# A change to a kernel

A Trainium2 kernel in Tile. Each change is traced through the code before it is run; then its result is given, and at the end why.

## The inputs

From the reference program:

~~~python
D_MODEL = 1024
BATCH = 1
SEQ = 512
DEPTH = 1
PLE_DIM = 256
CONV_WIDTH = 1024
CONV_K = 3
N_HEADS = 4
QK_DIM = 1024
V_DIM = 2048
DK = QK_DIM // N_HEADS
DV = V_DIM // N_HEADS
CHUNK = 64
EPS = 1e-6
SPLIT_SIZES = (CONV_WIDTH, CONV_WIDTH, CONV_WIDTH, CONV_WIDTH,
               QK_DIM, QK_DIM, V_DIM, V_DIM, V_DIM, N_HEADS, N_HEADS,
               D_MODEL, D_MODEL)
N_IN = sum(SPLIT_SIZES)
SPLIT_POINTS = tuple(int(s) for s in np.cumsum(SPLIT_SIZES)[:-1])
kernel_name = "hybrid_shortconv_mlstm_gated_merge"
_drawn_inputs = setup_inputs
def setup_inputs(seed: int = 0) -> dict:
    key = jax.random.key(seed)
    ks = jax.random.split(key, 16)
    nrm = jax.random.normal
    f32 = jnp.float32
    x = nrm(ks[0], (BATCH, SEQ, D_MODEL), f32)
    p = nrm(ks[1], (DEPTH, BATCH, SEQ, PLE_DIM), f32)
    g_mix = 1.0 + 0.02 * nrm(ks[2], (DEPTH, D_MODEL), f32)
    w_in = nrm(ks[3], (DEPTH, D_MODEL, N_IN), f32) * D_MODEL ** -0.5
    conv_w = nrm(ks[4], (DEPTH, CONV_K, CONV_WIDTH), f32) * CONV_K ** -0.5
    conv_b = 0.02 * nrm(ks[5], (DEPTH, CONV_WIDTH), f32)
    w_a_out = nrm(ks[6], (DEPTH, CONV_WIDTH, D_MODEL), f32) * CONV_WIDTH ** -0.5
    gb_noise = 0.1 * nrm(ks[7], (DEPTH, 2 * N_HEADS), f32)
    f_offset = jnp.concatenate([jnp.zeros((N_HEADS,), f32), jnp.linspace(3.0, 6.0, N_HEADS, dtype=f32)])
    b_gates = gb_noise + f_offset
    g_head = 1.0 + 0.02 * nrm(ks[8], (DEPTH, V_DIM), f32)
    w_b_out = nrm(ks[9], (DEPTH, V_DIM, D_MODEL), f32) * V_DIM ** -0.5
    w_o = nrm(ks[10], (DEPTH, D_MODEL, D_MODEL), f32) * D_MODEL ** -0.5
    g_ple = 1.0 + 0.02 * nrm(ks[11], (DEPTH, D_MODEL), f32)
    w_ple_gate = nrm(ks[12], (DEPTH, D_MODEL, D_MODEL), f32) * D_MODEL ** -0.5
    w_ple = nrm(ks[13], (DEPTH, PLE_DIM, D_MODEL), f32) * PLE_DIM ** -0.5
    g_final = 1.0 + 0.02 * nrm(ks[14], (D_MODEL,), f32)
    return {"x": x, "p": p, "g_mix": g_mix, "w_in": w_in, "conv_w": conv_w,
            "conv_b": conv_b, "w_a_out": w_a_out, "b_gates": b_gates,
            "g_head": g_head, "w_b_out": w_b_out, "w_o": w_o, "g_ple": g_ple,
            "w_ple_gate": w_ple_gate, "w_ple": w_ple, "g_final": g_final}
def setup_inputs(seed=0):
    import zlib
    import numpy as np
    out = dict(_drawn_inputs(seed))
    spreads = {}
    factors = {'g_mix': 4.185,
     'conv_b': 44.696,
     'g_head': 64.0,
     'g_ple': 64.0,
     'g_final': 8.251,
     'p': 8.0,
     'w_ple_gate': 8.0,
     'w_ple': 8.0}
    for name, (base, spread) in spreads.items():
        noise = np.random.default_rng([zlib.crc32(name.encode()), seed]).standard_normal(out[name].shape)
        drawn = base * np.exp(spread * noise) if base else spread * noise
        out[name] = __import__('jax').numpy.asarray(drawn.astype(out[name].dtype))
    for name, factor in factors.items():
        out[name] = (out[name] * factor).astype(out[name].dtype)
    return out
~~~

## The kernel

This version passes the check below. Parts that the changes do not touch are left out, as marked.

~~~python
from collections import deque
from contextlib import ExitStack
import concourse.bass as bass
import concourse.tile as tile
from concourse import mybir
from concourse.masks import make_identity
from concourse._compat import with_exitstack
F32 = mybir.dt.float32
F32R = mybir.dt.float32r
AF = mybir.ActivationFunctionType
ALU = mybir.AluOpType
P = 128
S = 512
NT = S // P
D = 1024
KT = D // P
PLE = 256
NH = 4
DK = 256
DV = 512
EPS = 1e-6
NEG = -1e30
LOW = 2.0 ** -32
XA, BA, CA, ZA = 0, 1024, 2048, 3072
Q, K, V, O, ZB = 4096, 5120, 6144, 8192, 10240
IG, GA, GB = 12288, 12296, 13320
HC = 4
HH = HC // 2
CW = 512
NRAW = 4
@with_exitstack
def hybrid_block(ctx, tc, x, p, g_mix, w_in, conv_w, conv_b, w_a_out, b_gates, g_head,
# ... lines 33 to 35 left out
    ET = mybir.EngineType
    ctx.enter_context(tc.manual_schedule(engines={ET.PE, ET.Activation, ET.DVE, ET.Pool}))
    const = ctx.enter_context(tc.tile_pool(name="const", bufs=1))
    wraw = ctx.enter_context(tc.tile_pool(name="wraw", bufs=NRAW))
    wsplit = ctx.enter_context(tc.tile_pool(name="wsplit", bufs=2))
    ps_mm = ctx.enter_context(tc.tile_pool(name="ps_mm", bufs=4, space=bass.MemoryType.PSUM))
    ps_x = ctx.enter_context(tc.tile_pool(name="ps_x", bufs=4, space=bass.MemoryType.PSUM))
    dram = ctx.enter_context(tc.tile_pool(name="dram", bufs=1, space=bass.MemoryType.DRAM))
    def open_pool(name, bufs=1, **kw):
        c = tc.tile_pool(name=name, bufs=bufs, reuse_waits="tile", **kw)
        return c, c.__enter__()
    def close(*cs):
        for c in cs:
            c.__exit__(None, None, None)
# ... lines 50 to 56 left out
    H2 = S // 2
    def chunk(view, k0, pieces):
        got, pos = [], 0
        for c, n in pieces:
            got.append((view[:, k0:k0 + HC, c:c + n], slice(0, HC), slice(pos, pos + n)))
            pos += n
        chunks.append(got)
        return len(chunks) - 1
    def block(view, pieces, halves=(0, HC)):
        for k0 in halves:
            operands.append((chunk(view, k0, pieces), []))
    def pair(view, p1, p2, on_dve=0):
        where = ((p1, 0), (p1, HC), (p2, HC), (p2, 0)) if on_dve == 2 else ((p1, 0), (p1, HC), (p2, 0), (p2, HC))
        b11, b21, b12, b22 = (chunk(view, k, p) for p, k in where)
        if on_dve == 2:
            b12, b22 = b22, b12
        e2, e3 = (dve if on_dve >= n else None for n in (2, 1))
        t3 = [(b12, b22, e3)]
        operands.extend([(b11, [(b11, b12, None)]), (b21, [] if e3 else t3), (b11, [(b11, b22, e2)]),
                         (b22, t3 if e3 else []), (b11, [(b11, b21, e2)]), (b12, []), (b11, [])])
# ... lines 77 to 111 left out
    for i, (r, add) in enumerate(operands):
        last_use[r] = i
        for to, c, eng in add:
# ... lines 115 to 119 left out
    def load_raw(between=None):
        i = state["raw"]
        state["raw"] += 1
        raws[i] = spare[i] if i in spare else wraw.tile([P, HC, CW], F32, name=f"wraw{i}", tag="wraw")
        for src, ks, cs in chunks[i]:
            nc.sync.dma_start(raws[i][:, ks, cs], src)
            if between:
                between = between()
        if i in begun:
            active.append(begin_sum(i))
    def add_chunk(to, c, ks):
        for src, _, cs in chunks[c]:
            nc.gpsimd.dma_start(raws[to][:, ks, cs], src[:, ks, :], accum_op=ALU.add)
    def begin_sum(i):
        yield
        yield
        for h in range(2):
            add_chunk(i, begun[i], slice(HH * h, HH * h + HH))
    def load_free():
        while state["raw"] < len(chunks):
            i = state["raw"]
            if (spare[i] is None) if i in spare else (sum(c not in spare for c in raws) >= NRAW):
                break
            load_raw()
    def split_tiles(i, h):
        parts = [wsplit.tile([P, HH, CW], F32R, name=f"w{u}{i}{h}", tag=f"w{u}{h}", align_bytes=256)
                 for u in ("hi", "lo")]
        splits.setdefault(i, []).append(parts)
        return raws[operands[i][0]][:, HH * h:HH * h + HH, :], *parts
    def split_half(i, h, e_lo=None):
        t, hi, lo = split_tiles(i, h)
        act.activation(hi, t, AF.Copy)
        (e_lo or dve).tensor_tensor(lo, t, hi.bitcast(F32), ALU.subtract)
        ks = slice(HH * h, HH * h + HH)
        for to, c, eng in operands[i][1]:
            if eng is not None:
                eng.tensor_tensor(raws[to][:, ks, :], raws[to][:, ks, :], raws[c][:, ks, :], ALU.add)
            else:
                add_chunk(to, c, ks)
        if h == 1:
            done(i)
    def done(i):
        for c in [c for c in raws if last_use[c] == i]:
            del raws[c]
        load_free()
    def queue_split():
        i = state["split"]
        if i < len(operands):
            state["split"] = i + 1
            pieces.extend((i, h) for h in range(2))
    def next_operand(follow=True):
        i = state["use"]
        state["use"] += 1
        while pieces:
            split_half(*pieces.popleft())
        if follow:
            queue_split()
        got = splits.pop(i)
        return [[got[kt // HH][u][:, kt % HH, :] for kt in range(HC)] for u in range(2)]
    def tick():
        new = [g for g in fresh if not next(g, True)]
        fresh.clear()
        if pieces:
            split_half(*pieces.popleft())
        active[:] = [g for g in active if not next(g, True)] + new
    def step(*some):
        tick()
        fresh.extend(g for g in some if g is not None)
    def drain():
        while active or fresh:
            tick()
    def mm3(ps, a, b, first, last, **kw):
        pe.matmul(ps, lhsT=a[0], rhs=b[0], start=first, stop=False, **kw)
        pe.matmul(ps, lhsT=a[0], rhs=b[1], start=False, stop=False, **kw)
        pe.matmul(ps, lhsT=a[1], rhs=b[0], start=False, stop=last, **kw)
    def cut(hi, lo, src, scale=None):
        if scale is None:
            act.activation(hi, src, AF.Copy)
            dve.tensor_tensor(lo, src, hi.bitcast(F32), ALU.subtract)
        else:
            act.activation(hi, src, AF.Copy, scale=scale)
            dve.scalar_tensor_tensor(lo, src, scale, hi.bitcast(F32), ALU.mult, ALU.subtract)
    def newton(e, a, r):
        dve.tensor_tensor(e, a, r, ALU.mult)
        dve.tensor_tensor(e, e, r, ALU.mult)
        dve.tensor_scalar(e, e, -0.5, 1.5, ALU.mult, ALU.add)
    ident = const.tile([P, P], F32, name="ident")
    make_identity(nc, ident)
    cmask = const.tile([P, P], F32, name="cmask")
# ... lines 209 to 211 left out
    mhalf = const.tile([P, NT], F32, name="mhalf")
    pool.memset(mhalf, -0.5)
    ones = const.tile([P, 1], F32, name="ones")
    dve.memset(ones, 1.0)
    c158 = const.tile([P, 1], F32, name="c158")
    dve.memset(c158, 1.875)
    ple_d = dram.tile([P, NT, D], F32, name="ple_d")
    mx_d = dram.tile([NH, S], F32, name="mx_d")
    yt_d = [dram.tile([P, 2, HC, H2], F32, name=f"yt_d{h}") for h in range(NH)]
    qk_d = {h: dram.tile([P, 4, S], F32, name=f"qk_d{h}") for h in (1, 3)}
    sg_d = [dram.tile([P, NT, CW], F32, name=f"sg_d{g}") for g in range(4)]
    z_d = {h: dram.tile([P, NT, DV], F32, name=f"z_d{h}") for h in (1, 3)}
    hn_ctx, hnp = open_pool("hn", side="right")
    hn_hi = hnp.tile([P, KT, S], F32R, name="hn_hi", align_bytes=256)
    hn_lo = hnp.tile([P, KT, S], F32R, name="hn_lo", align_bytes=256)
    hn = (hn_hi, hn_lo)
    hs_ctx, hsp = open_pool("hs", side="right")
    hs = {i: [hsp.tile([P, HC, H2], F32R, name=f"hs{i}{u}", align_bytes=256) for u in range(2)] for i in (1, 0, 3, 2)}
    tp_ctx, tp = open_pool("temps")
    def temp(tag, name=None, dt=F32):
        return tp.tile([P, S], dt, name=name or tag, tag=tag, bufs={"c": 3}.get(tag, 2))
    order = ["ma", "mb"]
    def bank(m, tag=None):
        return ps_mm.tile([P, S], F32, name="mm", tag=tag or order[m // 2], bufs=2)
    def block_fm(post=None):
        pss = [None] * 4
        for c in range(2):
            w = next_operand()
            for m in range(4):
                if c == 0:
                    pss[m] = bank(m)
                for kt in range(HC):
                    mm3(pss[m], [u[kt][:, m * P:(m + 1) * P] for u in w], [u[:, c * HC + kt, :] for u in hn],
                        c == 0 and kt == 0, c == 1 and kt == HC - 1)
                step(post(m, pss[m]) if c == 1 else None)
    def strassen(lhs, sink, fm=False, groups=1, place=None, at_once=False):
        acc, bb, cc, sn, sv = ([None, None] for _ in range(5))
        def product(j, banks, tag, task):
            for g in range(groups):
                w = next_operand()
                x = lhs[j * groups + g]
                for i in range(2):
                    if tag and g == 0:
                        banks[i] = bank(i, tag)
                    for f in (range(2) if fm else (0,)):
                        for kt in range(HC):
                            if fm:
                                f0 = (2 * i + f) * P
                                o, a, b = banks[i][:, f * H2:(f + 1) * H2], [u[kt][:, f0:f0 + P] for u in w], [u[:, kt, :] for u in x]
                            else:
                                o, a, b = banks[i], [u[:, kt, i * P:(i + 1) * P] for u in x], [u[kt] for u in w]
# ... lines 263 to 265 left out
        def snap(to, i, tag, src, scale):
            to[i] = temp(tag)
            act.activation(to[i], src, AF.Copy, scale=scale)
        def out(u, v, op, n, t):
            c = place(n, t) if place else temp("c")
            dve.tensor_tensor(c, u, v, op)
            return c
        def t1(i):
            snap(sn, i, "s", acc[i], 1.0)
            yield
        def t2(i):
            c = out(sn[i], bb[i], ALU.add, 0, i)
            yield
            yield from sink(0, i, c)
        def t3(i):
            snap(sv, i, "v", cc[i], 1.0)
            yield
        def t5(i):
            snap(sn, i, "s", acc[i], -1.0)
            c = out(sn[i], cc[i], ALU.subtract, 1, i)
            yield
            yield from sink(1, i, c)
        def t6(i):
            snap(sn, i, "s", acc[i], -1.0)
            c = out(sn[i], sv[i], ALU.subtract, 1, 2 + i)
            if not at_once:
                yield
            yield from sink(1, 2 + i, c)
# ... lines 294 to 302 left out
    def sink_conv(c, zb, ya, last):
# ... lines 304 to 307 left out
        def turned():
            pts = [ps_x.tile([P, S], F32, name="ptu", tag="x") for _ in range(2)]
            for f in range(2):
                for t in range(NT):
                    pe.transpose(pts[f][:, t * P:(t + 1) * P], um[:, t, f * P:(f + 1) * P], ident)
            return pts
        def taps(f, pt):
            for j in (1, 0):
                to = v[:, f, 2 - j:]
                dve.scalar_tensor_tensor(to, pt[:, :S - 2 + j], w[f][j], to, ALU.mult, ALU.add)
        def gated(f):
            dve.tensor_tensor(v[:, f, :], v[:, f, :], g[:, f, :], ALU.mult)
        def high(f):
            act.activation(ya[0][:, c + f, :], v[:, f, :], AF.Copy)
        def rest(f):
            dve.tensor_tensor(ya[1][:, c + f, :], v[:, f, :], ya[0][:, c + f, :].bitcast(F32), ALU.subtract)
        def move(i, on_dve, of=blocks, to=g):
            k, q = divmod(i, P // B)
            src = of[k * B:(k + 1) * B].rearrange("p t (f q a) -> p t f q a", q=P // B, a=B)[:, :, :, q]
            dst = to[q * B:(q + 1) * B].rearrange("p f (t b a) -> p t f b a", t=NT, a=B)[:, :, :, k]
            if on_dve:
                dve.tensor_copy(dst, src)
            else:
                act.activation(dst, src, AF.Copy)
        def first_tap(f, pt):
            act.activation(v[:, f, :], pt, AF.Identity, scale=w[f][2], bias=b[f])
        def after():
            yield
            late = not ya
            if late:
                ya.extend(hp.tile([P, KT, S], F32R, name=f"ya{i}", tag=t, align_bytes=256) for i, t in enumerate(("qk", "vv")))
# ... lines 339 to 341 left out
            else:
                plan = ((2, []), (2, [0]), (2, [1]), (3, []), (3, []), (4, []))
            pts = turned()
            todo = deque(range((P // B) ** 2))
            for i, (n, firsts) in enumerate(plan):
                for f in firsts:
                    first_tap(f, pts[f])
                if i in (4, 5):
                    taps(i - 4, pts[i - 4])
                for _ in range(n):
                    move(todo.popleft(), False)
                yield
            assert not todo
            for some in (gated, high):
                for f in range(2):
                    some(f)
# ... lines 358 to 361 left out
        def after_last():
            yield
            bu = zb[:, :, :H2]
            for t in range(0, NT, 2):
                dve.transpose(bu[:, t:t + 2, :], um[:, t:t + 2, :])
# ... lines 367 to 376 left out
            for f in range(2):
                taps(f, ut[:, f, :])
            for some in (gated, high, rest):
                for f in range(2):
                    some(f)
                yield
        def product_of(t, x, y):
            dve.tensor_tensor(um[:, t, :], x, y, ALU.mult)
            if t == NT - 1:
                active.append(after_last() if last else after())
            yield
        def sink(n, t, src):
            if n == 0:
                if t < 2:
                    dve.tensor_tensor(um[:, t, :], src[:, :H2], src[:, H2:], ALU.mult)
                    return
                x = temp("c", "cx")[:, :H2]
                act.activation(x, src[:, :H2], AF.Copy)
                active.append(product_of(t, x, src[:, H2:]))
                yield
            elif t % 2:
                bs, zs = (zb[:, t - 1:t + 1, i * H2:(i + 1) * H2] for i in range(2))
                z = temp("e", "cz").rearrange("p (t f) -> p t f", t=2)
                act.activation(z, zs, AF.Sigmoid)
                dve.tensor_tensor(bs, bs, zs, ALU.mult)
# ... lines 402 to 405 left out
        return sink
    start_ctx, sp = open_pool("start")
    pin = sp.tile([P, NT, PLE], F32, name="pin", tag="hsf0", align_bytes=256)
    p_v = p[0, 0].rearrange("(t p) c -> p t c", p=P)
    state["raw"] = 1
    raws[0] = wraw.tile([P, HC, CW], F32, name="wraw0", tag="wraw")
    def load_ple(q, queue=nc.sync):
        src, ks, cs = chunks[0][q]
        queue.dma_start(raws[0][:, ks, cs], src)
    for i, queue in enumerate((nc.sync, nc.scalar)):
        queue.dma_start(pin[:, 2 * i:2 * i + 2, :], p_v[:, 2 * i:2 * i + 2, :])
    for q in range(2):
        load_ple(q)
    warm, *ptp = (ps_x.tile([P, S], F32, name="ptp", tag="x") for _ in range(3))
    zeros = [nc.const_aps.tensor(0.0, [P, n], F32).bitcast(F32R) for n in (P, S)]
    for _ in range(8):
        pe.matmul(warm, lhsT=zeros[0], rhs=zeros[1], start=True, stop=True)
    pT = [sp.tile([P, 2, S], F32R, name=f"pT{i}", tag="pT" if i else "hsf1", align_bytes=256) for i in range(2)]
    wg = sp.tile([P, KT, P], F32R, name="wg", align_bytes=256)
    prow = sp.tile([64, P], F32, name="prow")
    wg_raw = sp.tile([P, KT, 2 * NH], F32, name="wg_raw")
    bg = sp.tile([NH, 2], F32, name="bg")
    ss = sp.tile([P, NT], F32, name="ss")
    tmp = [sp.tile([P, NT], F32, name=f"rtmp{i}") for i in range(3)]
    ples = [temp(u, f"ple{i}") for i, u in enumerate("cccessvv")]
    xin = sp.tile([P, NT, D], F32, name="xin", tag="xin")
    hnf = sp.tile([P, KT, S], F32, name="hnf")
    sq = hnf[:, 0:2, :].rearrange("p k s -> p (k s)")
    x_v = x[0].rearrange("(t p) d -> p t d", p=P)
    for t in range(NT):
        nc.sync.dma_start(xin[:, t, :], x_v[:, t, :])
        if t % 2:
            load_ple(2 + t // 2)
    pool.memset(wg.bitcast(F32), 0.0)
    nc.sync.dma_start(prow[0:8, :], g_mix[0].rearrange("(c p) -> c p", p=P))
    nc.sync.dma_start(prow[8:32, :], conv_w[0].rearrange("j (c p) -> (j c) p", p=P))
    nc.sync.dma_start(prow[32:40, :], conv_b[0].rearrange("(c p) -> c p", p=P))
    nc.sync.dma_start(prow[40:56, :], g_head[0].rearrange("(c p) -> c p", p=P))
    nc.sync.dma_start(prow[56:64, :], g_ple[0].rearrange("(c p) -> c p", p=P))
    load_raw()
    nc.sync.dma_start(wg_raw, w_in_v[:, :, IG:IG + 2 * NH])
    nc.sync.dma_start(bg, b_gates[0].rearrange("(g h) -> h g", g=2))
    prm = const.tile([P, 64], F32, name="prm")
    gm = prm[:, 0:8]
    cw = prm[:, 8:32]
    cb = prm[:, 32:40]
    gh = prm[:, 40:56]
    gp = prm[:, 56:64]
    def turn_p(k):
        for t in range(NT):
            pe.transpose(ptp[k][:, t * P:(t + 1) * P], pin[:, t, k * P:(k + 1) * P], ident)
    def square_x(t):
        act.activation(sq, xin[:, t, :], AF.Square, accum_out=ss[:, t:t + 1])
    def power_x(t):
        dve.tensor_scalar(tmp[0][:, t:t + 1], ss[:, t:t + 1], 1.0 / D, EPS, ALU.mult, ALU.add)
        pool.tensor_tensor(tmp[1][:, t:t + 1], tmp[0][:, t:t + 1], mhalf[:, :1], ALU.pow)
    def newton_x(t):
        a, r, e = (u[:, t:t + 1] for u in tmp)
        dve.scalar_tensor_tensor(e, r, a, r, ALU.mult, ALU.mult)
        dve.tensor_scalar(e, e, -0.5, 1.5, ALU.mult, ALU.add)
    def scale_x(t, cs):
        dve.tensor_scalar(xin[:, t, cs], xin[:, t, cs], *(u[:, t:t + 1] for u in tmp[1:]), ALU.mult, ALU.mult)
    def turn_x(k, ts=range(NT), pt=None):
        if pt is None:
            pt = ps_x.tile([P, S], F32, name="pt", tag="x")
        for t in ts:
            pe.transpose(pt[:, t * P:(t + 1) * P], xin[:, t, k * P:(k + 1) * P], ident)
        return pt
    def cut_x(k, pt):
        cut(hn_hi[:, k, :], hn_lo[:, k, :], pt, gm[:, k:k + 1])
    def join_x(k):
        dve.tensor_tensor(hnf[:, k:k + 2, :], hn_hi[:, k:k + 2, :].bitcast(F32), hn_lo[:, k:k + 2, :].bitcast(F32), ALU.add)
    def keep_ple(t, n, on_dve=False):
        u, ps = ples[4 * n + t], pss[n, t]
        if on_dve:
            dve.tensor_copy(u, ps)
        else:
            act.activation(u, ps, AF.Copy)
    for h in range(2):
        split_tiles(0, h)
    def quarter(q):
        hi, lo = (u[:, q % HH, :] for u in splits[0][q // HH])
        return hi, lo, raws[0][:, q, :]
    def high(q):
        hi, _, raw = quarters[q]
        act.activation(hi, raw, AF.Copy)
    def low(hi, lo, src):
        dve.tensor_tensor(lo, src, hi.bitcast(F32), ALU.subtract)
    quarters = [quarter(q) for q in range(4)]
    whi, wlo = ([u[i] for u in quarters] for i in range(2))
    splits.pop(0)
    state["split"] = 2
    state["use"] = 1
    del raws[0]
    pss = {(0, t): bank(t) for t in range(NT)}
    PART = [(0, 0), (1, 0), (0, 1)]
    def ple_pass(n, k, i, ts=range(NT)):
        u, v = PART[i]
        for t in ts:
            pe.matmul(pss[n, t], lhsT=pT[u][:, k, t * P:(t + 1) * P], rhs=(whi, wlo)[v][2 * n + k],
                      start=(k, i) == (0, 0), stop=(k, i) == (1, 2))
    first, second = (0, 1), (2, 3)
    turn_p(0)
    dve.tensor_copy(pT[0][:, 0, :], ptp[0])
    high(0)
    low(pT[0][:, 0, :], pT[1][:, 0, :], ptp[0])
    low(*quarters[0])
    turn_p(1)
    high(1)
    low(*quarters[1])
    cut(pT[0][:, 1, :], pT[1][:, 1, :], ptp[1])
    for t in first:
        square_x(t)
    for i in range(3):
        ple_pass(0, 0, i)
    for t in range(NT):
        for i in range(3):
            ple_pass(0, 1, i, (t,))
    whole, front, back = slice(0, D), slice(0, CW), slice(CW, D)
    power_x(0)
    keep_ple(0, 0, True)
    high(2)
    newton_x(0)
    power_x(1)
    scale_x(0, whole)
    keep_ple(1, 0)
    keep_ple(2, 0)
    low(*quarters[2])
    newton_x(1)
    for cs in (front, back):
        scale_x(1, cs)
    for t in second:
        square_x(t)
    power_x(2)
    dve.tensor_copy(whi[3], quarters[3][2])
    power_x(3)
    keep_ple(3, 0)
    for t in second:
        newton_x(t)
        scale_x(t, front)
    pss.update({(1, t): ps_x.tile([P, S], F32, name="mmp", tag="x") for t in range(NT)})
    for i in range(3):
        ple_pass(1, 0, i)
    pts = [turn_x(k, first, bank(k)) for k in range(HC - 1)]
    pe.transpose(pts[2][:, H2:H2 + 64], prow, ident[:64, :64])
    for i in range(2):
        ple_pass(1, 1, i)
    pts.append(turn_x(HC - 1, first, bank(HC - 1)))
    dve.tensor_copy(prm, pts[2][:, H2:H2 + 64])
    low(*quarters[3])
    split_half(1, 0)
    for k in range(HC):
        turn_x(k, second, pts[k])
    ple_pass(1, 1, 2)
    for k in range(HC):
        if k == HC - 1:
            keep_ple(0, 1)
        cut_x(k, pts[k])
        if k == 1:
            for t in second:
                scale_x(t, back)
    for t in range(1, NT):
        keep_ple(t, 1)
    split_half(1, 1, pool)
    for g in range(2):
        src = wg_raw[:, :, g * NH:(g + 1) * NH]
        dve.tensor_copy(wg[:, :, 32 * g:32 * g + NH], src)
        dve.tensor_tensor(wg[:, :, 64 + 32 * g:64 + 32 * g + NH], src,
                          wg[:, :, 32 * g:32 * g + NH].bitcast(F32), ALU.subtract)
    for n in range(2):
        for t in range(NT):
            nc.sync.dma_start(ple_d[:, t, n * CW:(n + 1) * CW], ples[4 * n + t])
    load_free()
    pss = [bank(m) for m in range(4)]
    state["use"] = 2
    state["split"] = 3
    w = splits.pop(1)
    for h in range(2):
        for m in range(4):
            for kt in range(HH):
                mm3(pss[m], [u[:, kt, m * P:(m + 1) * P] for u in w[h]], [u[:, h * HH + kt, :] for u in hn],
                    h == 0 and kt == 0, False)
            if HC * h + m in range(1, HC + 1):
                k = HC * h + m + HC - 1
                cut_x(k, turn_x(k))
            if h and m % 2:
                split_half(2, m // 2)
            if m % 2:
                join_x(HC * h + m - 1)
    def left():
        a11, a12 = (hnf[:, c * HC:(c + 1) * HC, :H2] for c in range(2))
        a21, a22 = (hnf[:, c * HC:(c + 1) * HC, H2:] for c in range(2))
        hsf = [sp.tile([P, HC, H2], F32, name=f"hsf{i}", tag=f"hsf{i}", align_bytes=256) for i in range(2)]
        yield
# ... lines 600 to 604 left out
        yield
        low = None
        for i, src, scale in ((0, hsf[0], 1.0), (3, a12, 1.0), (1, hsf[1], -1.0), (2, a21, 1.0)):
            act.activation(hs[i][0], src, AF.Copy, scale=scale)
            if low:
                dve.scalar_tensor_tensor(*low)
            low = (hs[i][1], src, scale, hs[i][0].bitcast(F32), ALU.mult, ALU.subtract)
            yield
        dve.scalar_tensor_tensor(*low)
    hq = [[u[:, c * HC:(c + 1) * HC, v * H2:(v + 1) * H2] for u in hn] for c, v in ((0, 0), (1, 0), (1, 1))]
    hn_lhs = [hq[0], hq[1], hs[0], hs[3], hs[1], hs[2], hq[2]]
    def keep_qk(m, ps, wait=None):
        u = temp("eevv"[m], "qk_s")
        act.activation(u, ps, AF.Copy)
        if wait is None:
            nc.gpsimd.dma_start(qk_d[1][:, m, :], u)
        else:
            wait.append(u)
        yield
    B = nc.vector.STREAM_SQUARE_SIZE
    rows32 = sp.tile([B, 8, S], F32, name="rows", tag="xin")
    rows = rows32[:NH]
    turned = sp.tile([B, 14, P], F32, name="turned")
    li, lf, la, u1, off, bcf, ul0f, mxf = (rows[:, i, :] for i in range(8))
    bc, ul0, mx, lfv = (u.rearrange("h (t l) -> h t l", l=P) for u in (bcf, ul0f, mxf, lf))
    PAIR = {(j, t): t * (t + 1) // 2 + j for t in range(NT) for j in range(t + 1)}
    ul = rows[:, 2:5, :].rearrange("h a b -> h (a b)").rearrange("h (n s) -> h n s", s=P)
    mrow = lf
    carry = const.tile([NH, NT], F32, name="carry")
# ... lines 634 to 677 left out
    colsb = const.tile([P, 56], F32, name="colsb")
    enm = const.tile([P, NT, NH], F32, name="enm")
    cols = const.tile([P, 8, NT], F32, name="cols")
    w = next_operand()
    psg = ps_x.tile([P, S], F32, name="psg", tag="x")
    for k in range(KT):
        pe.matmul(psg, lhsT=wg[:, k, :], rhs=hn_hi[:, k, :], start=k == 0, stop=False)
        pe.matmul(psg, lhsT=wg[:, k, :], rhs=hn_lo[:, k, :], start=False, stop=k == KT - 1)
    active.append(gate_rows())
    active.append(left())
# ... lines 688 to 692 left out
    def sink_gate(g):
        def sink(n, t, src):
            sg = temp("e", "sg") if n == 0 and t > 1 else src
            act.activation(sg, src, AF.Sigmoid)
            nc.gpsimd.dma_start(sg_d[g + n][:, t, :], sg)
            yield
        return sink
# ... lines 700 to 703 left out
    POFF = [0, 512, 896, 1152]
    T0 = [0, 128, 256, 384]
    def ptile(u, j, t):
        a = POFF[j] + (t - j) * P
        return u[:, a:a + P]
    def turning(h, half, place=None):
        both = hp.tile([P, 2, NT, DV], F32, name="yc", tag="vv", align_bytes=256)
# ... lines 711 to 718 left out
        def turn(y, t):
            dve.transpose(blocks[:, t % n, :], y[:, t, :])
        def move(i, on_dve):
            b, q = divmod(i, P // B)
            src = blocks[b * B:(b + 1) * B].rearrange("p t (v q a) -> p t v q a", q=P // B, a=B)[:, :, :, q]
            dst = spread[q * B:(q + 1) * B].rearrange("p v (t b a) -> p t v b a", t=n, a=B)[:, :, :, b]
            if on_dve:
                dve.tensor_copy(dst, src)
            else:
                act.activation(dst, src, AF.Copy)
        def put(i, queue=nc.gpsimd):
            queue.dma_start(yt_d[h][:, i], spread if half else spread[:, :, i * H2:(i + 1) * H2])
        return turn, move, put, spare
    def moves(move, plan):
        todo = deque(range((P // B) ** 2))
        for n_act, n_dve in plan:
            for i in range(max(n_act, n_dve)):
                if i < n_act:
                    move(todo.popleft(), False)
                if i < n_dve:
                    move(todo.popleft(), True)
            yield
        assert not todo
# ... lines 742 to 761 left out
    def qk_tile():
        both = hp.tile([P, 2, 4, S], F32R, name="qk", tag="qk", align_bytes=256)
        return [both[:, i] for i in range(2)]
    def recut(h, raw, qk):
        for _ in range(7):
            yield
        for m in range(4):
            nc.sync.dma_start(raw[:, m, :], qk_d[h][:, m, :])
        for _ in range(5):
            yield
        qk.extend(qk_tile())
        for m in range(4):
            cut(qk[0][:, m, :], qk[1][:, m, :], raw[:, m, :])
            if m < 3:
                yield
    den, dabs, inv, hss, hr, *htmp = (cols[:, i, :] for i in range(8))
    mxbs = []
    def load_maxima(h):
        mxbs.append(hq2.tile([P, S], F32, name="mxb"))
        nc.scalar.dma_start(mxbs[0], mx_d[h].partition_broadcast(P))
    def scores(h, qk, pr, pp, done):
# ... lines 783 to 792 left out
        mxd = hq2.tile([P, NT, P], F32, name="mxd")
# ... lines 794 to 798 left out
        for k in range(NT + 3):
            if k < NT:
                t0 = min(T0[k], 256)
                sc[k] = ps_x.tile([P, S], F32, name="sc", tag="x")
# ... lines 803 to 838 left out
    def head(h, qk):
        vv = []
        def sink_qk(n, t, src):
            fs, ps = slice(2 * (t % 2), 2 * (t % 2) + 2), slice(t // 2 * H2, (t // 2 + 1) * H2)
            src = src.rearrange("p (f s) -> p f s", f=2)
            if n == 1:
                nc.gpsimd.dma_start(qk_d[h + 1][:, fs, ps], src)
                return
            for _ in range(4 if t < 2 else 0):
                yield
            if not qk:
                qk.extend(qk_tile())
            cut(*[u[:, fs, ps] for u in qk], src)
            yield
        if h == 2:
            strassen(hn_lhs, sink_qk, True)
        pr = [hq2.tile([P, 1280], F32R, name=f"pr{i}", align_bytes=256) for i in range(2)]
        pp = hq2.tile([P, 1280], F32, name="pp")
        gt = []
        def sink_vo(n, t, src):
            if n == 0:
                for _ in range(2 if t < 2 and h else 0):
                    yield
                if not vv:
                    both = hp.tile([P, 2, NT, DV], F32R, name="vv", tag="vv", align_bytes=256)
# ... lines 864 to 875 left out
        def scored():
            both = hp.tile([P, 2, NT, DV], F32, name="gty", tag="qk", align_bytes=256)
            gt.extend(both[:, i] for i in range(2))
            if h % 2:
                nc.gpsimd.dma_start(gt[0], z_d[h])
# ... lines 881 to 883 left out
        def weighted_sum(t, ps):
            dve.tensor_scalar(y[:, t, :], ps, inv[:, t:t + 1], None, ALU.mult)
            junk = temp("e", "junk")
            act.activation(junk, y[:, t, :], AF.Square, accum_out=hss[:, t:t + 1])
            if (h, t) == (NH - 1, NT - 1):
                yield from rsqrt()
            yield
        for t in range(NT):
            ps = ps_x.tile([P, S], F32, name="pv", tag="x")
# ... lines 893 to 895 left out
        def norm(t):
            dve.scalar_tensor_tensor(y[:, t, :], y[:, t, :], hr[:, t:t + 1], gt[:, t, :], ALU.mult, ALU.mult)
        def rsqrt():
            a, r, e = htmp
            dve.tensor_scalar(a, hss, 1.0 / DV, EPS, ALU.mult, ALU.add)
            pool.tensor_tensor(r, a, mhalf, ALU.pow)
            yield
            newton(e, a, r)
            dve.tensor_tensor(hr, r, e, ALU.mult)
            for t in range(NT) if h % 2 else ():
                norm(t)
                if t == 1:
                    yield
# ... lines 909 to 948 left out
    m = mp.tile([P, NT, D], F32, name="m", tag="m")
    cv_ctx, cvp = open_pool("conv")
    zb = cvp.tile([P, NT, S], F32, name="zb")
# ... lines 952 to 956 left out
    yf = {h: (wbp if h == 3 else yfp).tile([P, 2, HC, H2], F32, name=f"yf{h}", tag=f"yf{h}", align_bytes=256) for h in (0, 2, 1, 3)}
    for h in (0, 2, 1, 3):
        nc.gpsimd.dma_start(yf[h], yt_d[h])
    hsf = wbp.tile([P, 2, HC, H2], F32, name="yhs", tag="yhs", align_bytes=256)
    hsf = [hsf[:, g] for g in range(2)]
    units = {}
    def left_high(k):
        j, g = divmod(k, 2)
        a11, a21, a12, a22 = (yf[2 * g + r][:, v] for r, v in ((0, 0), (0, 1), (1, 0), (1, 1)))
        src = (a11, a12, hsf[g], a12, a11, a21, a22)[j]
        both = wbp.tile([P, 2, HC, H2], F32R, name=f"l{k}", tag=f"ring{k % 3}", align_bytes=256)
        units[k] = [both[:, u] for u in range(2)]
        scale = -1.0 if j == 4 else 1.0
        act.activation(units[k][0], src, AF.Copy, scale=scale)
        return lambda: dve.scalar_tensor_tensor(both[:, 1], src, scale, both[:, 0].bitcast(F32), ALU.mult, ALU.subtract)
    def scale_head(h):
        for v in range(HC):
            act.activation(yf[h][:, :, v, :], yf[h][:, :, v, :], AF.Copy, scale=gh[:, HC * h + v:HC * h + v + 1])
# ... lines 975 to 998 left out
    def first_quarter(i):
        if i == 12:
            first.append(sgp.tile([P, 2, CW], F32, name="mblocks", align_bytes=256))
        if i in (13, 14):
            dve.transpose(first[0][:, i - 13, :], m[:, i - 13, :CW])
        for b, q in (divmod(j, P // B) for j in range(*{18: (0, 4), 20: (4, 9), 21: (9, 16)}.get(i, (0, 0)))):
            src = first[0][b * B:(b + 1) * B].rearrange("p t (v q a) -> p t v q a", q=P // B, a=B)[:, :, :, q]
            dst = f22[q * B:(q + 1) * B].rearrange("p v (t b a) -> p t v b a", t=2, a=B)[:, :, :, b]
            act.activation(dst, src, AF.Copy)
    first = []
    def left_heads():
        yield
        for k in range(3, 14):
# ... lines 1012 to 1018 left out
            if k == 5:
                spare[place_b12] = wbp.tile([P, HC, CW], F32, name="wraws", tag="yhs", align_bytes=256)
# ... lines 1021 to 1026 left out
    def load_gate(to):
        if todo:
            n, t = todo.popleft()
            nc.gpsimd.dma_start(to, sg_d[n][:, t, :])
            sgb.append(to)
    def gate_conv(n):
        sga = [temp(u, "sga") for u in ("ssvv", "sscc")[n]]
        for t in range(NT):
            nc.sync.dma_start(sga[t], sg_d[2 + n][:, t, :])
        def post(t, ps):
            dve.tensor_tensor(m[:, t, n * CW:(n + 1) * CW], sga[t], ps, ALU.mult)
            yield
        return post
    active.append(left_first())
    pss = {(n, t): ps_x.tile([P, S], F32, name="mma", tag="x") if n else bank(t) for n in range(2) for t in range(NT)}
    post = [gate_conv(0)]
    for c in range(2):
# ... lines 1044 to 1059 left out
        if c == 0:
            close(cv_ctx)
            sg_ctx, sgp = open_pool("gates")
            for i in range(4):
                load_gate(temp("e", "sgb") if i > 1 else sgp.tile([P, S], F32, name=f"sgx{i}"))
    la = hp.tile([P, 2, 2, HC, H2], F32R, name="la", tag="qk", align_bytes=256)
    xr = hp.tile([P, NT, D], F32, name="xr", tag="vv", align_bytes=256)
    xs = [xr[:, (t + 2) % NT, :] for t in range(NT)]
# ... lines 1068 to 1072 left out
    def quarter_turned(h, n):
        pts = [ps_x.tile([P, S], F32, name="pth", tag="x") for _ in range(2)]
        for i in range(HC):
            for t in range(2):
                k = n * HC + i
                pe.transpose(pts[i // 2][:, (i % 2) * H2 + t * P:(i % 2) * H2 + (t + 1) * P],
                             m[:, 2 * h + t, k * P:(k + 1) * P], ident)
        return [(slice(2 * i, 2 * i + 2), pts[i].rearrange("p (f s) -> p f s", f=2)) for i in range(2)]
    def cut_quarter(to, q):
        for ks, pt in q:
            cut(*[u[:, ks, :] for u in to], pt)
    made = []
    def keep_quarter(to, q):
        for ks, pt in q:
            act.activation(to[:, ks, :], pt, AF.Copy)
    def lefts_1():
        assert len(made) == 14 or max(made) >= 11
        q = quarter_turned(0, 1)
        yield
        keep_quarter(f21, q)
        yield
        yield
        dve.tensor_tensor(f1, f22, f21, ALU.subtract)
        yield
        yield
        cut(*o_s1, f1)
    def lefts_2():
        q = quarter_turned(1, 1)
        yield
        cut_quarter(o_a11, q)
        yield
        for ks, pt in q:
            f11.append((ks, temp("c", "f11")))
            act.activation(f11[-1][1].rearrange("p (f s) -> p f s", f=2), pt, AF.Copy)
    def lefts_3():
# ... lines 1108 to 1124 left out
        u = yfp.tile([P, 2, HC, H2], F32R, name="lc", tag="yf2", align_bytes=256)
# ... lines 1126 to 1131 left out
    def sink_heads(n, t, src):
        sg = sgb.popleft()
        mc = m[:, t, n * CW:(n + 1) * CW]
        dve.tensor_tensor(sg, sg, src, ALU.mult)
        dve.tensor_tensor(mc, mc, sg, ALU.add)
        yield
        if n == 1 and t % 2:
            active.append((lefts_1, lefts_2)[t // 2]())
        yield
        load_gate(sg)
    def load_x():
        for i, t in enumerate((2, 3, 0, 1)):
            if i % 2 == 0:
                yield
            for n in range(2):
                nc.scalar.dma_start(xs[t][:, n * CW:(n + 1) * CW], x[0, t * P:(t + 1) * P, n * CW:(n + 1) * CW])
# ... lines 1148 to 1153 left out
    ls = wop.tile([P, 2, 2, HC, H2], F32R, name="ls", tag="ls", align_bytes=256)
    o_s4, o_s3 = ([ls[:, i, v] for v in range(2)] for i in range(2))
    lb = ep.tile([P, 2, 2, HC, H2], F32R, name="lb", tag="lb", align_bytes=256)
    o_s2, o_a12 = ([lb[:, i, v] for v in range(2)] for i in range(2))
    gfin = ep.tile([P, D], F32, name="gfin")
    ess = ep.tile([P, NT, 2], F32, name="ess")
    etot = ep.tile([P, NT], F32, name="etot")
    er = ep.tile([P, NT], F32, name="er")
    etmp = [ep.tile([P, NT], F32, name=f"etmp{i}") for i in range(3)]
    half = [slice(0, CW), slice(CW, D)]
    ple = {}
    def load_ends():
        u = wop.tile([P, NT, D], F32, name="ple", tag="ls", align_bytes=256)
        for t in (2, 3, 0, 1):
            nc.sync.dma_start(u[:, t, :], ple_d[:, t, :])
            ple[t] = u[:, t, :]
        nc.sync.dma_start(gfin, g_final.partition_broadcast(P))
    h2 = {}
    def turn_to(h, n):
        if h not in h2:
            u = (hp if h else ep).tile([P, 2, KT, H2], F32R, name="h2", tag=("lb", "qk")[h], align_bytes=256)
            h2[h] = [u[:, v] for v in range(2)]
        pts = [ps_x.tile([P, S], F32, name="ptk", tag="x") for _ in range(2)]
        at = [pts[i % 2][:, i // 2 * H2:(i // 2 + 1) * H2] for i in range(HC)]
        for i in range(HC):
            for t in range(2):
                k = n * HC + i
                pe.transpose(at[i][:, t * P:(t + 1) * P], xs[2 * h + t][:, k * P:(k + 1) * P], ident)
        yield
        if (h, n) == (0, 0):
# ... lines 1184 to 1187 left out
        to = yf[1][:, 1]
# ... lines 1189 to 1195 left out
    def residual(row, n, op, src, last):
        def post(i):
            t = 2 * (2 - row) + i
            sl = xs[t][:, half[n]]
            dve.tensor_tensor(sl, sl, src[i], op)
            at_once = (row, n) == (2, 0)
# ... lines 1202 to 1212 left out
    def square(t, n):
        act.activation(temp("c", "esq"), xs[t][:, half[n]], AF.Square, accum_out=ess[:, t, n:n + 1])
    for left, banks, tag, row, n, op, last in (
            (o_a11, acc, order[0], 1, 0, ALU.add, False),
# ... lines 1217 to 1224 left out
        for i in range(2):
            if tag:
                banks[i] = ps_x.tile([P, S], F32, name="mmb", tag="x") if tag == "x" else bank(i, tag)
# ... lines 1228 to 1232 left out
    def norm_scale():
        yield
        a, r, e = etmp
        dve.tensor_tensor(etot, ess[:, :, 0], ess[:, :, 1], ALU.add)
        dve.tensor_scalar(a, etot, 1.0 / D, EPS, ALU.mult, ALU.add)
        pool.tensor_tensor(r, a, mhalf, ALU.pow)
        yield
        newton(e, a, r)
        dve.tensor_tensor(er, r, e, ALU.mult)
    active.append(norm_scale())
    fss = ep.tile([P, NT, 4], F32, name="fss")
    xg = mp.tile([P, NT, D], F32, name="xg", tag="m")[:, :, half[0]]
    def gated(ps, t, c):
        sl = xs[t][:, c]
        g = temp("e")[:, :c.stop - c.start]
        act.activation(g, ps, AF.Sigmoid, scale=er[:, t:t + 1])
        dve.tensor_tensor(g, g, ple[t][:, c], ALU.mult)
        dve.tensor_tensor(sl, sl, g, ALU.add)
    def squares(t, c, i, on_dve=False):
        if on_dve:
            junk = temp("c")[:, :c.stop - c.start]
            dve.scalar_tensor_tensor(junk, xs[t][:, c], 1.0, xs[t][:, c], ALU.mult, ALU.mult, accum_out=fss[:, t, i:i + 1])
            return
        act.activation(temp("c")[:, :c.stop - c.start], xs[t][:, c], AF.Square, accum_out=fss[:, t, i:i + 1])
    def gate_embedding(t, ps):
        gated(ps, t, half[0])
        yield
        squares(t, half[0], 0)
        pool.tensor_tensor(xg[:, t, :], xs[t][:, half[0]], gfin[:, half[0]], ALU.mult)
    def lhs_x(t, k):
        return [u[:, k, t % 2 * P:(t % 2 + 1) * P] for u in h2[t // 2]]
    pss = [None] * NT
    w = {}
    for c, ts in ((0, (2, 3)), (1, (2, 3)), (1, (0, 1)), (0, (0, 1))):
# ... lines 1267 to 1269 left out
        for t in ts:
            if begin:
                pss[t] = bank(t)
            for kt in range(HC):
                mm3(pss[t], lhs_x(t, c * HC + kt), [u[kt] for u in w[c]], begin and kt == 0, not begin and kt == HC - 1)
# ... lines 1275 to 1277 left out
    base = ep.tile([P, NT], F32, name="base")
    wl = []
    def last_part(t, cs, a, b, ps):
        for c in cs:
            if c == len(wl):
                wl.append(next_operand())
            for kt in range(HC):
                mm3(ps[:, :b - a], lhs_x(t, c * HC + kt), [u[kt][:, a:b] for u in wl[c]], c == 0 and kt == 0, c == 1 and kt == HC - 1)
            tick()
    fs = ep.tile([P, NT], F32, name="fs")
    def power(t, i):
        a, r, _ = (u[:, t:t + 1] for u in etmp)
        dve.tensor_scalar(a, fss[:, t, i:i + 1], 1.0 / D, base[:, t:t + 1], ALU.mult, ALU.add)
        pool.tensor_tensor(r, a, mhalf[:, :1], ALU.pow)
    def final_scale(t):
        a, r, e = (u[:, t:t + 1] for u in etmp)
        dve.scalar_tensor_tensor(e, r, a, r, ALU.mult, ALU.mult)
        dve.tensor_scalar(e, e, -0.5, 1.5, ALU.mult, ALU.add)
        dve.tensor_tensor(fs[:, t:t + 1], r, e, ALU.mult)
    def final(t, n, on_act=False):
        y = temp("sv"[n], "y")
        f = fs[:, t:t + 1]
        if n:
            dve.scalar_tensor_tensor(y, xs[t][:, half[n]], f, gfin[:, half[n]], ALU.mult, ALU.mult)
        elif on_act:
            act.activation(y, xg[:, t, :], AF.Copy, scale=f)
        else:
            dve.tensor_scalar(y, xg[:, t, :], f, None, ALU.mult)
        (nc.scalar if on_act and t == NT - 1 else nc.sync).dma_start(out[0, t * P:(t + 1) * P, half[n]], y)
    pss = [bank(t) for t in range(NT)]
    for t in range(2):
        last_part(t, [0], 0, CW, pss[t])
    drain()
    for t in range(3):
        last_part(t, [1] if t < 2 else [0, 1], 0, CW, pss[t])
    psl = ps_x.tile([P, S], F32, name="mml", tag="x")
    last_part(3, [0, 1], 0, CW // 2, pss[3])
    last_part(3, [0, 1], CW // 2, CW, psl)
    dve.tensor_scalar(base, fss[:, :, 0], 1.0 / D, EPS, ALU.mult, ALU.add)
    dve.tensor_scalar(base[:, 3:4], base[:, 3:4], LOW, None, ALU.mult)
    q = [slice(CW, CW + CW // 2), slice(CW + CW // 2, D)]
    gated(pss[0], 0, half[1])
    squares(0, half[1], 1)
# ... lines 1321 to 1325 left out
    for n in range(2):
        final(0, n)
    final_scale(1)
    for n in range(2):
        final(1, n)
    gated(pss[2], 2, half[1])
    squares(2, half[1], 1)
    power(2, 1)
    gated(pss[3][:, :CW // 2], 3, q[0])
    squares(3, q[0], 1)
    final_scale(2)
    final(2, 1)
    dve.tensor_scalar(base[:, 3:4], fss[:, 3, 1:2], LOW / D, base[:, 3:4], ALU.mult, ALU.add)
    gated(psl[:, :CW // 2], 3, q[1])
    a, r, e = (u[:, 3:4] for u in etmp)
    act.activation(e, ones, AF.Abs_reciprocal_sqrt)
    squares(3, q[1], 2, True)
    act.activation(r, fss[:, 3, 2:3], AF.Abs_reciprocal_sqrt, scale=LOW / D, bias=base[:, 3:4])
    dve.tensor_scalar(a, fss[:, 3, 2:3], LOW / D, base[:, 3:4], ALU.mult, ALU.add)
    final(2, 0, True)
    dve.scalar_tensor_tensor(e, r, a, r, ALU.mult, ALU.mult)
    dve.tensor_scalar(a, e, 0.375, -1.25, ALU.mult, ALU.add)
    dve.scalar_tensor_tensor(e, e, a, c158, ALU.mult, ALU.add)
    dve.scalar_tensor_tensor(fs[:, 3:4], r, LOW ** 0.5, e, ALU.mult, ALU.mult)
    final(3, 0, True)
    final(3, 1)
    close(ep_ctx, mp_ctx, hp_ctx, tp_ctx, wo_ctx, yf_ctx)
_INS = ["x", "p", "g_mix", "w_in", "conv_w", "conv_b", "w_a_out", "b_gates", "g_head",
        "w_b_out", "w_o", "g_ple", "w_ple_gate", "w_ple", "g_final"]
def kernel(**inputs):
    import numpy as np
    import concourse.bacc as bacc
    from concourse.bass_utils import run_bass_kernel_spmd as run
    nc = bacc.Bacc("TRN2", target_bir_lowering=False, num_devices=1)
    arrays, args = {}, []
    for name in _INS:
        a = np.ascontiguousarray(inputs[name])
        arrays[f"in_{name}"] = a
        args.append(nc.dram_tensor(f"in_{name}", a.shape, mybir.dt.from_np(a.dtype), kind="ExternalInput").ap())
    args.append(nc.dram_tensor("out_0", (1, S, D), F32, kind="ExternalOutput").ap())
# ... lines 1366 to 1370 left out
~~~

## The check

Each version is built for the chip and then run in the instruction-level simulator with its race detector on. The run must end, and the outputs must be finite and agree with the reference within bounds. A version can fail by a data race, a semaphore race, a deadlock, NaN or inf, wrong values, a read of memory that it has not written, or a refusal by the build. The simulator fills memory that was never written with NaN and refuses most reads of bytes that still belong to an earlier tile. Tile gives a tile its slot at its first write; tiles of one tag take their slots in the order in which the code first writes them, while other ready work may be reordered; a deadlock over slots is found when the kernel is built. The race detector takes semaphore waits and drains, with what follows from them, as order. Queue order serves between TensorE's matmuls and transposes, except in the row-tile case below; on another engine it does not order a compute instruction's write after an earlier compute instruction's read, whatever the distance. It also counts as data races, when nothing orders them, two engines on one PSUM bank and 32-partition quadrant, reads included; two matmuls from different row tiles of one tiling mode into one bank and quadrant; and two Pool instructions in which different Q7 cores both read or both write the same 16 partitions, the cores being counted from each operand's start partition. A wait on an engine's compute instruction covers its earlier compute instructions. Most reads of SBUF or PSUM bytes last written under another tensor's name are refused, padding included.

## Change 1, to the kernel above

~~~diff
--- before.py
+++ after.py
@@ -423,6 +423,11 @@
     pT = [sp.tile([P, 2, S], F32R, name=f"pT{i}", tag="pT" if i else "hsf1", align_bytes=256) for i in range(2)]
     wg = sp.tile([P, KT, P], F32R, name="wg", align_bytes=256)
     prow = sp.tile([64, P], F32, name="prow")
+    nc.scalar.dma_start(prow[0:8, :], g_mix[0].rearrange("(c p) -> c p", p=P))
+    nc.scalar.dma_start(prow[8:32, :], conv_w[0].rearrange("j (c p) -> (j c) p", p=P))
+    nc.scalar.dma_start(prow[32:40, :], conv_b[0].rearrange("(c p) -> c p", p=P))
+    nc.scalar.dma_start(prow[40:56, :], g_head[0].rearrange("(c p) -> c p", p=P))
+    nc.scalar.dma_start(prow[56:64, :], g_ple[0].rearrange("(c p) -> c p", p=P))
     wg_raw = sp.tile([P, KT, 2 * NH], F32, name="wg_raw")
     bg = sp.tile([NH, 2], F32, name="bg")
     ss = sp.tile([P, NT], F32, name="ss")
@@ -437,11 +442,6 @@
         if t % 2:
             load_ple(2 + t // 2)
     pool.memset(wg.bitcast(F32), 0.0)
-    nc.sync.dma_start(prow[0:8, :], g_mix[0].rearrange("(c p) -> c p", p=P))
-    nc.sync.dma_start(prow[8:32, :], conv_w[0].rearrange("j (c p) -> (j c) p", p=P))
-    nc.sync.dma_start(prow[32:40, :], conv_b[0].rearrange("(c p) -> c p", p=P))
-    nc.sync.dma_start(prow[40:56, :], g_head[0].rearrange("(c p) -> c p", p=P))
-    nc.sync.dma_start(prow[56:64, :], g_ple[0].rearrange("(c p) -> c p", p=P))
     load_raw()
     nc.sync.dma_start(wg_raw, w_in_v[:, :, IG:IG + 2 * NH])
     nc.sync.dma_start(bg, b_gates[0].rearrange("(g h) -> h g", g=2))
@@ -518,10 +518,13 @@
         square_x(t)
     for i in range(3):
         ple_pass(0, 0, i)
+    pe.transpose(warm[:, :64], prow, ident[:64, :64])
+    dve.tensor_copy(prm, warm[:, :64])
     for t in range(NT):
         for i in range(3):
             ple_pass(0, 1, i, (t,))
     whole, front, back = slice(0, D), slice(0, CW), slice(CW, D)
+    part = sp.tile([P, 1], F32, name="part")
     power_x(0)
     keep_ple(0, 0, True)
     high(2)
@@ -532,12 +535,13 @@
     keep_ple(2, 0)
     low(*quarters[2])
     newton_x(1)
-    for cs in (front, back):
-        scale_x(1, cs)
-    for t in second:
-        square_x(t)
+    scale_x(1, front)
+    square_x(2)
     power_x(2)
-    dve.tensor_copy(whi[3], quarters[3][2])
+    act.activation(sq[:, front], xin[:, 3, front], AF.Square, accum_out=ss[:, 3:4])
+    dve.scalar_tensor_tensor(sq[:, back], xin[:, 3, back], 1.0, xin[:, 3, back], ALU.mult, ALU.mult, accum_out=part)
+    high(3)
+    dve.tensor_tensor(ss[:, 3:4], ss[:, 3:4], part, ALU.add)
     power_x(3)
     keep_ple(3, 0)
     for t in second:
@@ -547,22 +551,20 @@
     for i in range(3):
         ple_pass(1, 0, i)
     pts = [turn_x(k, first, bank(k)) for k in range(HC - 1)]
-    pe.transpose(pts[2][:, H2:H2 + 64], prow, ident[:64, :64])
-    for i in range(2):
+    ple_pass(1, 1, 0)
+    pts.append(turn_x(HC - 1, first, bank(HC - 1)))
+    for k in range(HC):
+        turn_x(k, second, pts[k])
+    for i in (1, 2):
         ple_pass(1, 1, i)
-    pts.append(turn_x(HC - 1, first, bank(HC - 1)))
-    dve.tensor_copy(prm, pts[2][:, H2:H2 + 64])
     low(*quarters[3])
     split_half(1, 0)
-    for k in range(HC):
-        turn_x(k, second, pts[k])
-    ple_pass(1, 1, 2)
     for k in range(HC):
         if k == HC - 1:
             keep_ple(0, 1)
         cut_x(k, pts[k])
         if k == 1:
-            for t in second:
+            for t in range(1, NT):
                 scale_x(t, back)
     for t in range(1, NT):
         keep_ple(t, 1)
@@ -585,9 +587,9 @@
             for kt in range(HH):
                 mm3(pss[m], [u[:, kt, m * P:(m + 1) * P] for u in w[h]], [u[:, h * HH + kt, :] for u in hn],
                     h == 0 and kt == 0, False)
-            if HC * h + m in range(1, HC + 1):
-                k = HC * h + m + HC - 1
-                cut_x(k, turn_x(k))
+            if HC * h + m in (2, 4):
+                for k in range(HC * h + m + 2, HC * h + m + 4):
+                    cut_x(k, turn_x(k))
             if h and m % 2:
                 split_half(2, m // 2)
             if m % 2:
@@ -1348,7 +1350,10 @@
     dve.scalar_tensor_tensor(e, e, a, c158, ALU.mult, ALU.add)
     dve.scalar_tensor_tensor(fs[:, 3:4], r, LOW ** 0.5, e, ALU.mult, ALU.mult)
     final(3, 0, True)
-    final(3, 1)
+    y = temp("v", "y")
+    for c in q:
+        dve.scalar_tensor_tensor(y[:, c.start - CW:c.stop - CW], xs[3][:, c], fs[:, 3:4], gfin[:, c], ALU.mult, ALU.mult)
+        nc.sync.dma_start(out[0, 3 * P:, c], y[:, c.start - CW:c.stop - CW])
     close(ep_ctx, mp_ctx, hp_ctx, tp_ctx, wo_ctx, yf_ctx)
 _INS = ["x", "p", "g_mix", "w_in", "conv_w", "conv_b", "w_a_out", "b_gates", "g_head",
         "w_b_out", "w_o", "g_ple", "w_ple_gate", "w_ple", "g_final"]
~~~

### Trace

1. The hunks in order.
(a) Five `prow` loads move from `nc.sync` after the x loads to `nc.scalar` right after the tile `prow`.
(b) `pe.transpose(warm[:, :64], prow, ...)` and `dve.tensor_copy(prm, warm[:, :64])` are added after `ple_pass(0, 0, i)`. A tile `part` [P, 1] joins the pool `start`.
(c) `scale_x(1, back)` leaves its place. Row tile 3 is squared half on ACT and half on DVE into `sq`, and the sums are joined in `ss[:, 3:4]`. `high(3)` replaces the DVE copy into `whi[3]`.
(d) PE order around the second PLE half: pass (1,1,0), then the fourth bank, then the `second` turns, then passes (1,1,1) and (1,1,2), with `low(*quarters[3])` and `split_half(1, 0)` after them. The old prow transpose goes.
(e) `scale_x(t, back)` now runs for t = 1, 2, 3.
(f) The later turns run at positions 2 and 4, two k each.
(g) The last output tile is written and stored in two column pieces.

2. Hunk (a). The rows are 0:8, 8:32, 32:40, 40:56 and 56:64, which cover all 64 partitions under the name `prow`. Is the first reader ordered behind five DMAs on another queue? The reader is the new transpose, and Tile generates the semaphores for each tile's accesses. The ACT queue already issues a plain `pin` load, so plain copies from HBM are legal there. This closes.

3. Hunk (b). `warm` is the first of three tiles of tag "x" (bufs 4). Its earlier writers are eight matmuls with `start=True, stop=True`. The transpose takes [64, 128] into [128, 64] fp32, which is 256 bytes of one bank, with identity [64, 64]. DVE then reads 64 columns that the transpose has just written. Do the four `mmp` tiles block on `warm`? Its last access is the prm copy, written before `pss.update(...)`, and that copy waits only on PE and the prow DMAs, neither of which waits on `mmp`. The slot is freed. The first readers of `prm` are through `gm` in `cut_x`, well after.

4. Space for `part`. The visible resident sum is: temps 18432, hn 32768, hs 32768, wraw 32768, wsplit 32768, together 149504. Pool `start`: pin, pT0, pT1 and wg 16384; small tiles 928; xin 16384; hnf 16384; turned 7168; part 32; together 57280. The visible const tiles add about 1824. The total is 208608 of about 212,800 bytes. Lines 209 to 211 and 634 to 677 are left out, so the total is not complete; the growth is 32 bytes.

5. Hunk (c), squares. `square_x(2)` writes all 1024 columns of `sq` on ACT. The next ACT write takes columns 0:512 and the DVE write takes 512:1024. The DVE write overlaps only the earlier ACT write of the same tile `hnf`, which Tile orders. The DVE operands are two SBUF inputs of xin with the same start partition 0, and the form with `accum_out` is that of `squares(..., True)`. Are the values still raw x? `scale_x` on tile 3 comes after `newton_x(3)`, so yes. `ss[:, 3:4]` gets the front sum, then plus `part`, which holds the back sum. `power_x(3)` reads the joined value. The arithmetic holds.

6. Hunk (c), `high(3)`. `quarters[3]` is (hi[:, 1, :], lo[:, 1, :], raws[0][:, 3, :]) for h = 1, kept in the list after `del raws[0]`. The activation writes `whi[3]` as F32R exactly as for q = 0, 1, 2. Its chunk is loaded by `load_ple(3)` in the x loop at t = 3. `whi[3]` is therefore written before pass (1,1,0).

7. Hunk (d), by hand. `PART = [(0, 0), (1, 0), (0, 1)]`, and the right operand is `(whi, wlo)[v][2 * n + k]`.
Pass (1,1,0): pT[0], `whi[3]`. Written in step 6.
Pass (1,1,1): u = 1, v = 0: pT[1], `whi[3]`. Written.
Pass (1,1,2): u = 0, v = 1: pT[0], `wlo[3]`.
Who writes `wlo[3]`? It is lo[:, 1, :] of the h = 1 tile. `low(*quarters[0])` and `low(*quarters[1])` write the h = 0 tile. `low(*quarters[2])` writes lo[:, 0, :] of the h = 1 tile. The only writer of index 1 is `low(*quarters[3])`.

8. Where does that writer now stand? The new text is `for i in (1, 2): ple_pass(1, 1, i)` followed by `low(*quarters[3])`. Before the change, `ple_pass(1, 1, 2)` stood after `low(*quarters[3])` and after the four turns. Could Tile reorder the read behind the write? Dependencies follow the traced order: the matmul is recorded first, so the later DVE write becomes a write after a read and waits for the matmul. No schedule can put the write first. The four matmuls t = 0..3 read 2048 bytes per partition of `wlo[3]` that nothing has written under that name.

9. Can older bytes be there instead? The tile is the first of tag "wlo1", made by `split_tiles(0, 1)`, with its slot given at the write of lo[:, 0, :]. No earlier wsplit tile had that tag, so its second half is memory never written, held as NaN by the simulator. Followed on, NaN would enter all four `mmp` banks, be copied by `keep_ple(t, 1)` and go to `ple_d`. The read itself comes first.

10. The rest of hunk (d). The fourth bank is tag "mb"; its slot needs `keep_ple` of the (0, t) banks, all issued by `keep_ple(3, 0)`. The `second` turns for k = 0..3 read xin columns 0:512, scaled by `scale_x(t, front)`. No cycle appears.

11. Hunk (e). xin[:, 1, 512:] is first transposed for k = 4, which comes after the cut loop; `tmp` column 1 is untouched by columns 2 and 3. Correct values.

12. Hunk (f). Position 2 makes k = 4, 5; position 4 makes k = 6, 7. `join_x(4)` is at position 5 and `join_x(6)` at position 7, both after their cuts. mm3 there uses k = 0..3 only.

13. Hunk (g). `q` is 512:768 and 768:1024, so y columns are 0:256 and 256:512. Each piece is written before its store, and `3 * P:` gives rows 384 to 511. The shapes agree at [128, 256].

14. Weighing. One fault was found, and it is certain on every schedule: `ple_pass(1, 1, 2)` reads `wlo[3]` ahead of its only writer. It could be reported as NaN, but the cause met first is the read of unwritten bytes. The forecast is a failure as a read of memory never written.

Verdict before the run: it reads memory that it has not written, or goes out of bounds (chance of passing: 3 in 100).

### Result

The version read memory that it had not written, or went out of bounds.

~~~text
RuntimeError: Attempt to read data for sbuf tensor wlo01_186 (id: 48) accessed memory that's uninitialized
~~~

## Trying a fix

Steps 7 and 8 found it: `wlo01_186` is the lo tile that `split_tiles(0, 1)` names with i = 0 and h = 1, and its second half is `wlo[3]`. The repair must record `low(*quarters[3])` before `ple_pass(1, 1, 2)`; ahead of the loop, both passes keep their place behind the turns.

~~~diff
--- before.py
+++ after.py
@@ -556,7 +556,7 @@
     for k in range(HC):
         turn_x(k, second, pts[k])
+    low(*quarters[3])
     for i in (1, 2):
         ple_pass(1, 1, i)
-    low(*quarters[3])
     split_half(1, 0)
     for k in range(HC):
~~~

With `low(*quarters[3])` recorded first, the four matmuls of `ple_pass(1, 1, 2)` wait for the write of `wlo[3]`. That write needs only `whi[3]` from `high(3)` and the loaded `raws[0]`, neither of which waits on these passes, so no cycle arises. No tile or byte is added. The remaining risk is a second fault that the early stop hid, such as in the `warm` transpose, the split squares or the last stores; all of these traced as sound. Chance of passing: 90 in 100.

The patched version passed the check.

The run confirms that the order of `low(*quarters[3])` and `ple_pass(1, 1, 2)` was the fault, and that no second fault stops the simulated version; the patched version was not run on a chip. The patch cures the fault. It gives up no part of the change and leaves the PE and DVE orders as they were. Between the two passes of the loop would serve too. No run tested the other hunks alone.

## Why change 1 failed

Tile orders accesses as the code traces them: a first write traced after a read can only wait for that read. The check refuses such a read of memory that has not been written. Before the change, the last pass stood after `low(*quarters[3])`, which made the pair a read after a write.

A chip would be harmed too (not run): the matmuls would add products with leftover SBUF bytes in place of the low part, into banks that `keep_ple` copies to the `ples` tiles, which are then stored to `ple_d`.

The trace in hindsight. Steps 7 to 9 decided it, and they hold.

Step 4 rested on left-out lines (209 to 211 and 634 to 677) and left its space total open. The failing version was built and simulated, and so was the patched version with the same tiles, so space is settled. The patched version keeps the `warm` transpose, the split squares, `high(3)`, the paired turns and the two-piece store, so the findings of steps 3, 5, 6 and 10 to 13 hold together in the simulator, though no run took those hunks one by one.

To carry over. When a change moves matmul passes or the splits that feed them, work out each pass's operand index and check that the writer of that exact row, high and low part separately, stands earlier in the code. Tile orders accesses as traced and will not move a later first write ahead of a read.
